# A change to a kernel

A Trainium2 kernel in raw Bass. Each change is traced through the code before it is run; then its result is given, and at the end why.

## The inputs

From the reference program:

~~~python
D_MODEL = 1024
BATCH = 1
SEQ = 1024
DEPTH = 1
MIX_WIDTH = D_MODEL
ATT_WIDTH = MIX_WIDTH // 2
SSD_WIDTH = MIX_WIDTH - ATT_WIDTH
DA_HEADS = 4
DA_HEAD_DIM = ATT_WIDTH // (2 * DA_HEADS)
DA_V_DIM = 2 * DA_HEAD_DIM
ROPE_THETA = 10000.0
Q_BLOCK = 128
SSD_HEAD_DIM = 64
SSD_HEADS = SSD_WIDTH // SSD_HEAD_DIM
SSD_GROUPS = 2
SSD_STATE = 128
SSD_CONV = 4
SSD_CHUNK = 128
PEER_HEADS = 8
PEER_NKEYS = 128
PEER_EXPERTS = PEER_NKEYS * PEER_NKEYS
PEER_TOPK = 16
PEER_DKEY = 256
PEER_TOKEN_BLOCK = 128
LN_EPS = 1e-5
RMS_EPS = 1e-5
QK_COLS = DA_HEADS * 2 * DA_HEAD_DIM
V_COLS = DA_HEADS * DA_V_DIM
SSD_BC = SSD_GROUPS * SSD_STATE
CONV_CH = SSD_WIDTH + 2 * SSD_BC
SPLIT_SIZES = [QK_COLS, QK_COLS, V_COLS, SSD_WIDTH, CONV_CH, SSD_HEADS]
IN_COLS = sum(SPLIT_SIZES)
kernel_name = 'hymba_diffattn_ssd_peer_deepnorm'
~~~

The reference program's inputs, by name, type and shape:

~~~text
x: float32 [1, 1024, 1024]
positions: int32 [1, 1024]
w_in: float32 [1, 1024, 3080]
w_out: float32 [1, 1024, 1024]
lambda_q1: float32 [1, 64]
lambda_k1: float32 [1, 64]
lambda_q2: float32 [1, 64]
lambda_k2: float32 [1, 64]
subln_g: float32 [1, 128]
conv_w: float32 [1, 4, 1024]
conv_b: float32 [1, 1024]
dt_bias: float32 [1, 8]
a_log: float32 [1, 8]
d_skip: float32 [1, 8]
ssd_norm_g: float32 [1, 512]
ln1_g: float32 [1, 1024]
ln1_b: float32 [1, 1024]
peer_wq: float32 [1, 1024, 2048]
peer_keys: float32 [1, 8, 2, 128, 128]
peer_u: float32 [1, 16384, 1024]
peer_v: float32 [1, 16384, 1024]
ln2_g: float32 [1, 1024]
ln2_b: float32 [1, 1024]
~~~

## The kernel

This version passes the check below. Parts that the changes do not touch are left out, as marked.

~~~python
import math
from contextlib import ExitStack
import numpy as np
import concourse.bass as bass
from concourse import mybir
F32 = mybir.dt.float32
U32 = mybir.dt.uint32
I32 = mybir.dt.int32
ALU = mybir.AluOpType
ACT = mybir.ActivationFunctionType
AX = mybir.AxisListType
P = 128
ATT = SSD = 512
DA_HEADS = 4
DA_DIM = 64
DA_V = 128
HALF = DA_DIM // 2
SSD_HEADS = 8
SSD_DIM = 64
CONV = 4
# ... lines 21 to 28 left out
D = 1024
T = 1024
NT = T // P
KC = D // P
HEADS = 8
NKEYS = 128
DKEY = 256
TOPK = 16
SLOTS = HEADS * TOPK
RING = 8
DIAGS = 8
LAG = 2
# ... lines 41 to 48 stand in the diff
            return (to or ctx).enter_context(nc.sbuf_tensor(name, shape, dt))
        def sem(name):
            return ctx.enter_context(nc.semaphore(name))
        bank = [ctx.enter_context(nc.psum_tensor(f"bank{i}", [P, 512], F32)) for i in range(4)]
        wide = [ctx.enter_context(nc.psum_tensor(f"wide{i}", [P, 1024], F32)) for i in range(2)]
        bank += [w[:, i * 512:(i + 1) * 512] for w in wide for i in range(2)]
# ... lines 55 to 66 stand in the diff
        minus_lam = sb("minus_lam", [P, 1])
        const_ready = sem("const_ready")
        w_out_in = sem("w_out_in")
# ... lines 70 to 75 stand in the diff
        cw = sb("cw", [P, KC, CONV], to=scan)
        cb = sb("cb", [P, KC], to=scan)
# ... lines 78 to 80 left out
        lam_exp = sb("lam_exp", [P, 2], to=scan)
        pos_i = sb("pos_i", [P, NT], I32, to=scan)
# ... lines 83 to 89 stand in the diff
        per_head = [P, NT, SSD_HEADS]
        xs = sb("xs", [P, SSD], to=scan)
# ... lines 92 to 120 left out
        trig_ready = sem("trig_ready")
# ... lines 122 to 153 left out
        XT, BC, L, YO, ST, YD = bank[2], bank[3], bank[4], bank[5], bank[6], bank[7]
        flat = "p c h -> p (c h)"
# ... lines 156 to 164 left out
        with nc.Block() as block:
# ... lines 166 to 211 left out
            def _(pe):
# ... lines 213 to 259 left out
                for n, (kind, _) in enumerate(blocks):
# ... lines 261 to 287 left out
                    if n == 1:
                        pe.wait_ge(dt_in, 16).then_inc(dt_in, -16)
                        for t in range(NT):
                            for c in range(KC):
                                last = mm.matmul(BC[:, t * SSD_HEADS:(t + 1) * SSD_HEADS], xt[:, c, t * P:(t + 1) * P],
# ... lines 293 to 297 left out
            def _(act):
# ... lines 299 to 301 left out
                act.dma_start(cw[:], conv_w).then_inc(small_in, 16)
                act.dma_start(cb[:], conv_b).then_inc(small_in, 16)
                act.dma_start(w_dt[:], w_in[:, 3072:3072 + SSD_HEADS].rearrange("(c p) n -> p c n", p=P)).then_inc(dt_in, 16)
                for dst, src in ((bias_dt, dt_bias), (log_a, a_log), (skip, d_skip), (norm_g, ssd_norm_g)):
                    act.dma_start(dst[:], src.partition_broadcast(P)).then_inc(vecs_in, 16)
                for free in (*bank_free, xt_free, l_free):
                    act.sem_inc(free, 1)
# ... lines 309 to 315 stand in the diff
                    act.wait_ge(conv_ready, 1).then_inc(conv_ready, -1)
                    act_.activation(xbc[:, ch, CONV - 1:], conv[:], ACT.Silu, bias=cb[:, ch:ch + 1])
                    act.drain().then_inc(conv_free, 1)
                def evacuate(dst, func, group):
                    act.wait_ge(act_group, 1).then_inc(act_group, -1)
                    act_.activation(dst, bank[group % 2][:], func).then_inc(bank_free[group % 2], 1)
                for ch in range(KC):
                    for half in range(2):
                        at = CONV - 1 + half * 512
# ... lines 325 to 381 left out
            def _(dve):
# ... lines 383 to 392 left out
                full = [P, NT, HALF]
# ... lines 394 to 400 stand in the diff
                    dve.drain()
# ... lines 402 to 539 left out
        probs = sb("probs", [P, 3, 2, T])
        wt = sb("wt", [P, 2, NT, P])
        xtile = sb("xtile", [P, D])
        res = sb("res", [P, D])
        x1 = sb("x1", [P, D])
        x1t = sb("x1t_out", [P, KC, P])
        g1 = sb("g1", [P, D])
        b1 = sb("b1", [P, D])
# ... lines 548 to 553 stand in the diff
        av = sb("av", [P, DA_HEADS])
        ar = sb("ar", [P, DA_HEADS])
        stats = sb("stats1", [P, 2, 6])
# ... lines 557 to 562 stand in the diff
        mx_ready = [sem(f"mx_ready{i}") for i in range(2)]
        probs_ready = sem("probs_ready")
        w_ready = sem("w_ready")
        t_done = [sem(f"t_done{i}") for i in range(2)]
        t_free = [sem(f"t_free{i}") for i in range(2)]
# ... lines 568 to 576 left out
        op_free = sem("op_free")
# ... lines 578 to 585 left out
        x1t_ready = sem("x1t_ready")
# ... lines 587 to 593 stand in the diff
        with nc.Block() as block:
            @block.sync
# ... lines 596 to 602 stand in the diff
                    sp.dma_start(x1_dram[t * P:(t + 1) * P, :], x1[:]).then_inc(x1_landed, 16)
                    sp.wait_ge(x1t_ready, 1).then_inc(x1t_ready, -1)
                    sp.dma_start(x1t_dram[t * P:(t + 1) * P, :], x1t[:].rearrange("p c n -> p (c n)")).then_inc(x1t_landed, 16)
                sp.wait_ge(x1_landed, 16).then_inc(x1_landed, -16)
# ... lines 607 to 612 stand in the diff
                        pool.tensor_tensor(ar[:], av[:], half_neg[:], ALU.pow).then_inc(ar_ready, 1)
                    if tail(n, 10) is not None:
# ... lines 615 to 617 left out
            def _(pe):
                pe.wait_ge(w_out_in, 32)
                def scores(n):
                    t, h = divmod(n, DA_HEADS)
                    keys = (t + 1) * P
                    for c in range(2):
                        rows = slice(c * DA_DIM, (c + 1) * DA_DIM)
                        pe.wait_ge(sc_free[c], 1).then_inc(sc_free[c], -1)
                        for k0 in range(0, keys, 512):
                            k1 = min(keys, k0 + 512)
                            diagonal = k1 == keys
                            last = mm.matmul(SC[c][:, k0:k1], q_t[rows, h, t * P:(t + 1) * P], k_t[rows, h, k0:k1],
                                             start=True, stop=not diagonal)
                            if diagonal:
                                last = mm.matmul(SC[c][:, k1 - P:k1], ident[:], mask_qk[:], start=False, stop=True)
                        last.then_inc(sc_done[c], 1)
# ... lines 634 to 644 stand in the diff
                        pe.wait_ge(pv_free, 1).then_inc(pv_free, -1)
                    pe.wait_ge(wt_ready, 1).then_inc(wt_ready, -1)
                    for k in range(t + 1):
                        last = mm.matmul(PV[:, h * P:(h + 1) * P], wt[:, n % 2, k, :], val[:, k, h * P:(h + 1) * P],
                                         start=(k == 0), stop=(k == t))
                    if h == DA_HEADS - 1:
                        last.then_inc(pv_done, 1)
# ... lines 652 to 689 stand in the diff
                        for c in range(2):
# ... lines 691 to 693 left out
                            act.drain().then_inc(sc_free[c], 1)
                        act.sem_inc(probs_ready, 1)
# ... lines 696 to 706 stand in the diff
                        act_.activation(att[:], PV[:], ACT.Copy)
# ... lines 708 to 733 stand in the diff
                for n in range(last_step + 1):
                    if n < items:
                        keys = (n // DA_HEADS + 1) * P
                        for c in range(2):
                            dve.wait_ge(sc_done[c], 1).then_inc(sc_done[c], -1)
# ... lines 739 to 742 left out
                    if 1 <= n < items + 1:
                        m = n - 1
                        keys = (m // DA_HEADS + 1) * P
# ... lines 746 to 784 left out
                    if tail(n, 11) is not None:
# ... lines 786 to 790 left out
                        vec.tensor_tensor(x1[:], x1[:], g1[:], ALU.mult)
                        dve.drain()
# ... lines 793 to 798 stand in the diff
    dve.drain()
# ... lines 800 to 803 left out
    vec.tensor_scalar(tmp, tmp, -0.5, 1.5, ALU.mult, ALU.add)
# ... lines 805 to 811 stand in the diff
        def ps(name, shape):
            return ctx.enter_context(nc.psum_tensor(name, shape, F32))
        def sem(name):
            return ctx.enter_context(nc.semaphore(name))
        wq = sb("wq", [P, KC, HEADS * DKEY])
        keys = sb("keys", [P, HEADS * 2 * NKEYS])
# ... lines 818 to 822 left out
        b2 = sb("b2", [P, D])
# ... lines 824 to 830 stand in the diff
        coef_v = sb("coef_v", [P, 2, TOPK])
        dots = sb("dots", [P, 2, TOPK])
        gelu = sb("gelu", [P, 2, TOPK])
        rsum = sb("rsum", [P, 1])
        zero = sb("zero2", [P, 512])
# ... lines 836 to 858 stand in the diff
        var = sb("var2", [P, 1])
# ... lines 860 to 862 left out
        q_ps = ps("q_ps", [P, 512])
        qt_ps = ps("qt_ps", [P, 512])
        sc_ps = ps("sc_ps", [P, 512])
        weights_in = sem("weights_in2")
# ... lines 867 to 877 left out
        ids_ready = sem("ids_ready")
        q_done = sem("q_done")
        q_copied = sem("q_copied")
        qt_done = sem("qt_done")
        qt_copied = sem("qt_copied")
        sc_done = sem("sc_done")
        sc_free = sem("sc_free")
        top_ready = sem("top_ready")
        top_free = sem("top_free")
# ... lines 887 to 898 left out
        consts = sem("consts2")
# ... lines 900 to 906 stand in the diff
            body(NT, False, True, True)
            body(NT + 1, False, False, True)
        def groups(eng, more, ended, sums, group, turn):
# ... lines 910 to 912 left out
            if more:
                with eng.Fori(1, HEADS // 2) as half:
                    for par in range(2):
                        group(half * 2 + par, par, sums)
# ... lines 917 to 925 stand in the diff
                    sp.dma_start(x1t_sel[:].rearrange("p c n -> p (c n)"),
                                 x1t_dram[bass.ds(r * P, P), :]).then_inc(sel_in, 16)
                if u:
                    sp.wait_ge(xu_free, 1).then_inc(xu_free, -1)
                    sp.dma_start(x1_u[:], x1_dram[bass.ds((r - 1) * P, P), :]).then_inc(xu_in, 16)
# ... lines 931 to 940 stand in the diff
            round_(NT + 1, False, False, True)
# ... lines 942 to 948 stand in the diff
            for m, diagonal in ((ident, 1.0), (alpha_ident, ALPHA)):
                pool.affine_select(out=m[:], in_=m[:], compare_op=ALU.not_equal, fill=diagonal, base=0,
                                   pattern=[[-1, P]], channel_multiplier=1).then_inc(consts, 1)
# ... lines 952 to 955 left out
            def round_(r, sel, u, ended):
                def group(g, par, v):
                    if u:
                        pool.wait_ge(ids_ready, 1).then_inc(ids_ready, -1)
                        pool.tensor_copy(ids_u[:, par, :], ids_all[:, bass.ds(((r - 1) * HEADS + g) * TOPK, TOPK)])\
                            .then_inc(pool_step, 1)
                        pool.wait_ge(pool_step, 1).then_inc(pool_step, -1)
                    if v:
                        pool.tensor_copy(ids_v[:, par, :], ids_all[:, bass.ds(((r - 1) * HEADS + g - LAG) * TOPK, TOPK)])\
                            .then_inc(pool_step, 1)
                        pool.wait_ge(pool_step, 1).then_inc(pool_step, -1)
                    for j in range(TOPK):
                        slot = j % RING
                        if u:
                            pool.wait_ge(u_free, 1).then_inc(u_free, -1)
                            gather(u_ring, slot, peer_u, ids_u, par, j, u_landed)
                        if v:
                            pool.wait_ge(v_free, 1).then_inc(v_free, -1)
                            gather(v_ring, slot, peer_v, ids_v, par, j, v_landed)
                if u or ended:
                    groups(pool, u, ended, u, group, lambda: None)
            rounds(pool, round_)
        @block.tensor
        def _(pe):
# ... lines 980 to 989 stand in the diff
                            last = nc.tensor.matmul(acc[c][:], zero[:, 0:P], zero[:], start=False, stop=True, skip_group_check=True)
                        last.then_inc(acc_done, 1)
                    if u:
                        pe.wait_ge(xu_for_pe, 1).then_inc(xu_for_pe, -1)
                        pe.wait_ge(acc_free, 1).then_inc(acc_free, -1)
                        for c in range(2):
                            last = nc.tensor.matmul(acc[c][:], alpha_ident[:], x1_u[:, c * 512:(c + 1) * 512],
                                                    start=True, stop=False, skip_group_check=True)
                        last.then_inc(opened, 1)
                def group(g, par, v):
# ... lines 1000 to 1012 left out
                    if sel:
                        for c in range(KC):
                            last = nc.tensor.matmul(q_ps[:, 0:DKEY], x1t_sel[:, c, :], wq[:, c, bass.ds(g * DKEY, DKEY)],
                                                    start=(c == 0), stop=(c == KC - 1))
                        last.then_inc(q_done, 1)
                    if v:
                        add_rows(4, 8)
# ... lines 1020 to 1026 stand in the diff
                    if sel:
# ... lines 1028 to 1034 stand in the diff
                        add_rows(12, 16)
                groups(pe, sel or u, ended, u, group, turn)
            rounds(pe, round_)
        @block.scalar
        def _(act):
            act.sem_inc(sel_free, 1)
            act.sem_inc(top_free, 1)
            act.wait_ge(consts, 3)
            def round_(r, sel, u, ended):
                def turn():
                    if ended:
                        act.wait_ge(var_ready, 1).then_inc(var_ready, -1)
                        nc.scalar.activation(std[:], var[:], ACT.Sqrt).then_inc(std_ready, 1)
                def group(g, par, v):
                    def diagonals(j0, j1):
                        for j in range(j0, j1):
                            act.wait_ge(diag_free, 1).then_inc(diag_free, -1)
                            nc.scalar.activation(diag[:, j % DIAGS, :], ident[:], ACT.Copy,
                                                 scale=coef_v[:, par, j:j + 1]).then_inc(diag_ready, 1)
                    if v:
                        act.wait_ge(coef_ready, 1).then_inc(coef_ready, -1)
                        nc.scalar.activation(coef_v[:, par, :], coef_all[:, bass.ds(((r - 1) * HEADS + g - LAG) * TOPK, TOPK)], ACT.Copy)
                        act.drain()
# ... lines 1058 to 1075 stand in the diff
                groups(act, sel or u, ended, u, group, turn)
                if sel:
                    act.sem_inc(sel_free, 1)
            rounds(act, round_)
        @block.vector
        def _(dve):
            vec = nc.vector
            dve.sem_inc(u_free, RING)
            dve.sem_inc(sc_free, 1)
            dve.sem_inc(xu_free, 1)
            dve.sem_inc(acc_free, 1)
            dve.sem_inc(diag_free, DIAGS - 1)
# ... lines 1088 to 1143 stand in the diff
                    dve.sem_inc(xu_for_pe, 1)
                if isinstance(r, int) and r == NT:
                    dve.wait_ge(top_free, 1).then_inc(top_free, -1)
                def group(g, par, v):
# ... lines 1148 to 1154 stand in the diff
                                                     ALU.mult, ALU.add, dots[:, par, j:j + 1]).then_inc(u_free, 1)
                    if u:
                        dve.drain().then_inc(dots_ready, 1)
                        at = bass.ds(((r - 1) * HEADS + g) * TOPK, TOPK)
# ... lines 1159 to 1187 left out
                if u:
                    dve.wait_ge(opened, 1).then_inc(opened, -1)
                    dve.sem_inc(xu_free, 1)
            rounds(dve, round_)
_INS = ['x', 'x_t', 'positions', 'w_in', 'w_out', 'lambda_q1', 'lambda_k1', 'lambda_q2', 'lambda_k2', 'subln_g', 'conv_w',
        'conv_b', 'dt_bias', 'a_log', 'd_skip', 'ssd_norm_g', 'ln1_g', 'ln1_b', 'peer_wq', 'peer_keys', 'peer_u', 'peer_v',
        'ln2_g', 'ln2_b']
def build(nc, x, x_t, positions, w_in, w_out, lambda_q1, lambda_k1, lambda_q2, lambda_k2, subln_g, conv_w, conv_b, dt_bias,
# ... lines 1196 to 1204 stand in the diff
    a = {name: np.asarray(v)[0] for name, v in inputs.items()}
# ... lines 1206 to 1219 left out
~~~

## The check

Each version is built for the chip and then run in the instruction-level simulator with its race detector on. The run must end, and the outputs must be finite and agree with the reference within bounds. A version can fail by a data race, a semaphore race, a deadlock, NaN or inf, wrong values, a read of memory that it has not written, or a refusal by the build. The simulator fills memory that was never written with NaN and refuses most reads of bytes that still belong to an earlier tile. The race detector takes semaphore waits and drains, with what follows from them, as order. Queue order serves between TensorE's matmuls and transposes, except in the row-tile case below; on another engine it does not order a compute instruction's write after an earlier compute instruction's read, whatever the distance. It also counts as data races, when nothing orders them, two engines on one PSUM bank and 32-partition quadrant, reads included; two matmuls from different row tiles of one tiling mode into one bank and quadrant; and two Pool instructions in which different Q7 cores both read or both write the same 16 partitions, the cores being counted from each operand's start partition. A wait on an engine's compute instruction covers its earlier compute instructions. Most reads of SBUF or PSUM bytes last written under another tensor's name are refused, padding included.

## Change 1, to the kernel above

~~~diff
--- before.py
+++ after.py
@@ -41,8 +41,76 @@
 ALPHA = 2.0 ** 0.25
 LN_EPS = 1e-5
 NEG = -3.0e38
+class Choice:
+    def __init__(self, sb, tag):
+        def buf(name, shape, dt=F32):
+            return sb(name + tag, shape, dt)
+        self.q_sb = buf("q_sb", [P, DKEY])
+        self.qt_sb = buf("qt_sb", [P, 2, P])
+        self.val = buf("val", [P, 2, TOPK])
+        self.idx = buf("idx", [P, 2, TOPK], U32)
+        self.idx_f = buf("idx_f", [P, 2, TOPK])
+        self.work = buf("work", [P, 2, NKEYS])
+        self.cand = buf("cand", [P, TOPK, TOPK])
+        self.cand2 = buf("cand2", [P, TOPK * TOPK])
+        self.top = buf("top", [P, TOPK])
+        self.neg_max = buf("neg_max", [P, 1])
+        self.pos = buf("pos", [P, TOPK], U32)
+        self.ab = buf("ab", [P, 2, TOPK], U32)
+        self.ab_f = buf("ab_f", [P, 2, TOPK])
+        self.onehot = buf("onehot", [P, 2, TOPK, TOPK])
+        self.picked = buf("picked", [P, 2, TOPK])
+        self.iota16 = buf("iota16", [P, TOPK])
+        self.iota_i = buf("iota_i", [P, TOPK], I32)
+def choose_experts(vec, dve, b, scores, ids, sc_done, sc_free, top_free, top_ready):
+    dve.wait_ge(sc_done, 1).then_inc(sc_done, -1)
+    for c in range(2):
+        s = scores[:, c * NKEYS:(c + 1) * NKEYS]
+        vec.max(b.val[:, c, 0:8], s)
+    dve.drain()
+    for c in range(2):
+        s = scores[:, c * NKEYS:(c + 1) * NKEYS]
+        vec.max_index(b.idx[:, c, 0:8], b.val[:, c, 0:8], s)
+        vec.match_replace(b.work[:, c, :], b.val[:, c, 0:8], s, NEG)
+    dve.drain().then_inc(sc_free, 1)
+    for c in range(2):
+        vec.max(b.val[:, c, 8:16], b.work[:, c, :])
+    dve.drain()
+    for c in range(2):
+        vec.max_index(b.idx[:, c, 8:16], b.val[:, c, 8:16], b.work[:, c, :])
+    vec.tensor_tensor(b.cand[:], b.val[:, 0, :].unsqueeze(2).broadcast_to([P, TOPK, TOPK]),
+                      b.val[:, 1, :].unsqueeze(1).broadcast_to([P, TOPK, TOPK]), ALU.add)
+    dve.drain()
+    vec.tensor_copy(b.idx_f[:], b.idx[:])
+    dve.wait_ge(top_free, 1).then_inc(top_free, -1)
+    flat = b.cand[:].rearrange("p a b -> p (a b)")
+    vec.max(b.top[:, 0:8], flat)
+    dve.drain()
+    vec.max_index(b.pos[:, 0:8], b.top[:, 0:8], flat)
+    vec.match_replace(b.cand2[:], b.top[:, 0:8], flat, NEG)
+    dve.drain()
+    vec.max(b.top[:, 8:16], b.cand2[:])
+    vec.tensor_scalar(b.neg_max[:], b.top[:, 0:1], -1.0, None, ALU.mult)
+    dve.drain().then_inc(top_ready, 1)
+    vec.max_index(b.pos[:, 8:16], b.top[:, 8:16], b.cand2[:])
+    dve.drain()
+    vec.tensor_scalar(b.ab[:, 0, :], b.pos[:], 4, None, ALU.logical_shift_right)
+    vec.tensor_scalar(b.ab[:, 1, :], b.pos[:], TOPK - 1, None, ALU.bitwise_and)
+    dve.drain()
+    vec.tensor_copy(b.ab_f[:], b.ab[:])
+    dve.drain()
+    full = [P, 2, TOPK, TOPK]
+    vec.tensor_tensor(b.onehot[:], b.ab_f[:].unsqueeze(3).broadcast_to(full),
+                      b.iota16[:].unsqueeze(1).unsqueeze(1).broadcast_to(full), ALU.is_equal)
+    dve.drain()
+    vec.tensor_tensor(b.onehot[:], b.onehot[:], b.idx_f[:].unsqueeze(2).broadcast_to(full), ALU.mult)
+    dve.drain()
+    vec.tensor_reduce(b.picked[:], b.onehot[:], AX.X, ALU.add)
+    dve.drain()
+    return vec.scalar_tensor_tensor(out=ids, in0=b.picked[:, 0, :],
+                             scalar=float(NKEYS), in1=b.picked[:, 1, :], op0=ALU.mult, op1=ALU.add)
 def build_mixer(nc, x, x_t, positions, w_in, w_out, lambdas, subln_g, conv_w, conv_b, dt_bias, a_log,
-                d_skip, ssd_norm_g, ln1_g, ln1_b, x1_dram, x1t_dram):
+                d_skip, ssd_norm_g, ln1_g, ln1_b, x1_dram, x1t_dram, peer_wq, keys_t, ids_first, exp_first):
     vec, act_, mm = nc.vector, nc.scalar, nc.tensor
     with ExitStack() as ctx:
         def sb(name, shape, dt=F32, to=None):
@@ -55,12 +123,10 @@
         ident = sb("ident", [P, P])
         upper = sb("upper", [P, P])
         ones = sb("ones", [P, P])
-        mask_sl = sb("mask_sl", [P, 4, P])
         mask_qk = sb("mask_qk", [P, P])
         q_t = sb("q_t", [P, DA_HEADS, T])
         k_t = sb("k_t", [P, DA_HEADS, T])
         val = sb("val1", [P, NT, ATT])
-        xt = sb("xt", [P, KC, T])
         w_ring = sb("w_ring", [P, 2, KC, 512])
         half_neg = sb("half_neg", [P, 4])
         lam = sb("lam", [P, 1])
@@ -70,6 +136,8 @@
         z = sb("z", [P, NT, SSD])
         step = sem("pool_step1")
         scan = ExitStack()
+        mask_sl = sb("mask_sl", [P, 4, P], to=scan)
+        xt = sb("xt", [P, KC, T], to=scan)
         xbc = sb("xbc", [P, KC, CONV - 1 + T], to=scan)
         dt_raw = sb("dt_raw", [P, NT * SSD_HEADS], to=scan)
         w_dt = sb("w_dt", [P, KC, SSD_HEADS], to=scan)
@@ -83,7 +151,7 @@
         pos_f = sb("pos_f", [P, NT], to=scan)
         freq = sb("freq", [P, HALF], to=scan)
         ang = sb("ang", [P, NT, HALF], to=scan)
-        turns = sb("turns", [P, 2, NT, HALF], to=scan)
+        whole = sb("whole", [P, NT, HALF], to=scan)
         trig = sb("trig", [P, 2, NT, HALF], to=scan)
         roped = sb("roped", [P, 2, ATT], to=scan)
         prod = sb("prod", [P, 2, ATT // 2], to=scan)
@@ -309,7 +377,7 @@
                 act.wait_ge(small_in, 16 * 7)
                 act.wait_ge(vecs_in, 64)
                 act.wait_ge(turns_ready, 1).then_inc(turns_ready, -1)
-                act_.activation(trig[:], turns[:], ACT.Sin).then_inc(trig_ready, 1)
+                act_.activation(trig[:], trig[:], ACT.Sin).then_inc(trig_ready, 1)
                 act.wait_ge(lam_ready, 1).then_inc(lam_ready, -1)
                 act_.activation(lam_exp[:], lam_dot[:], ACT.Exp).then_inc(lam_exped, 1)
                 def smooth(ch):
@@ -394,7 +462,7 @@
                 vec.tensor_tensor(ang[:], pos_f[:].unsqueeze(2).broadcast_to(full), freq[:].unsqueeze(1).broadcast_to(full), ALU.mult)
                 dve.drain()
                 for i, quarter in enumerate((0.25, 0.0)):
-                    t, n = turns[:, i], trig[:, i]
+                    t, n = trig[:, i], whole[:]
                     vec.tensor_scalar(n, ang[:], 1 / TURN, quarter, ALU.mult, ALU.add)
                     dve.drain()
                     vec.tensor_scalar(n, n, ROUND, None, ALU.add)
@@ -548,6 +616,7 @@
         att = sb("att", [P, ATT])
         att_sq = sb("att_sq", [P, ATT])
         sub_g = sb("sub_g", [P, DA_V])
+        mix_t = sb("mix_t", [P, KC, P])
         mx = sb("mx", [P, 2, 2])
         rsum = sb("rsum1", [P, 3, 2])
         rinv = sb("rinv", [P, 2])
@@ -557,6 +626,21 @@
         mv = sb("mv1", [P, 2])
         var = sb("var1", [P, 1])
         rstd = sb("rstd1", [P, 1])
+        b = Choice(sb, "_first")
+        x1t_first = sb("x1t_first", [P, KC, P])
+        wq_head = sb("wq_head", [P, 2, KC, DKEY])
+        keys_head = sb("keys_head", [P, 2, DKEY])
+        wq_in = [sem(f"wq_in{i}") for i in range(2)]
+        wq_free = sem("wq_free")
+        x1t_first_ready = sem("x1t_first_ready")
+        q_done = sem("q_done1")
+        q_copied = sem("q_copied1")
+        qt_done = sem("qt_done1")
+        qt_copied = sem("qt_copied1")
+        head_scored = sem("head_scored")
+        top_free = sem("top_free1")
+        top_ready = sem("top_ready1")
+        iota_ready = sem("iota_ready")
         norm_in = sem("norm_in")
         sc_done = [sem(f"sc_done{i}") for i in range(2)]
         sc_free = [sem(f"sc_free{i}1") for i in range(2)]
@@ -587,7 +671,11 @@
         x1t_landed = sem("x1t_landed")
         SC, TP, PV, OP = wide, bank[0:2], bank[2], bank[3]
         items = NT * DA_HEADS
-        last_step = items - 1 + 12
+        CHOICE = 15
+        last_step = CHOICE + DA_HEADS * (HEADS - 1) + 3
+        def choice(n, lag):
+            g, rest = divmod(n - CHOICE - lag, DA_HEADS)
+            return g if rest == 0 and 0 <= g < HEADS else None
         def tail(n, lag):
             t, rest = divmod(n - lag, DA_HEADS)
             return t if rest == 0 and 0 <= t < NT else None
@@ -596,7 +684,16 @@
             def _(sp):
                 for dst, src in ((g1, ln1_g), (b1, ln1_b), (sub_g, subln_g)):
                     sp.dma_start(dst[:], src.partition_broadcast(P)).then_inc(norm_in, 16)
+                def load_head(g):
+                    sp.dma_start(wq_head[:, g % 2, :, :],
+                                 peer_wq[:, g * DKEY:(g + 1) * DKEY].rearrange("(c p) n -> p c n", p=P)).then_inc(wq_in[g % 2], 16)
+                    sp.dma_start(keys_head[:, g % 2, :], keys_t[:, g * DKEY:(g + 1) * DKEY]).then_inc(wq_in[g % 2], 16)
+                for g in range(2):
+                    load_head(g)
                 for t in range(NT):
+                    if t >= 2:
+                        sp.wait_ge(wq_free, 1).then_inc(wq_free, -1)
+                        load_head(t)
                     sp.wait_ge(xtile_free, 1).then_inc(xtile_free, -1)
                     sp.dma_start(xtile[:], x[t * P:(t + 1) * P, :]).then_inc(xtile_in, 16)
                     sp.wait_ge(x1_ready, 1).then_inc(x1_ready, -1)
@@ -607,6 +704,7 @@
                 sp.wait_ge(x1t_landed, 16).then_inc(x1t_landed, -16)
             @block.gpsimd
             def _(pool):
+                pool.iota(b.iota_i[:], [[1, TOPK]], base=0, channel_multiplier=0).then_inc(iota_ready, 1)
                 for n in range(last_step + 1):
                     if tail(n, 7) is not None:
                         pool.wait_ge(av_ready, 1).then_inc(av_ready, -1)
@@ -634,11 +732,11 @@
                 def turn(n):
                     t = n // DA_HEADS
                     pe.wait_ge(w_ready, 1).then_inc(w_ready, -1)
-                    for b in range(t // 4 + 1):
-                        pe.wait_ge(t_free[b], 1).then_inc(t_free[b], -1)
-                        for k in range(4 * b, min(4 * b + 4, t + 1)):
-                            last = mm.transpose(TP[b][:, (k % 4) * P:(k % 4 + 1) * P], probs[:, n % 3, 0, k * P:(k + 1) * P], ident[:])
-                        last.then_inc(t_done[b], 1)
+                    for h2 in range(t // 4 + 1):
+                        pe.wait_ge(t_free[h2], 1).then_inc(t_free[h2], -1)
+                        for k in range(4 * h2, min(4 * h2 + 4, t + 1)):
+                            last = mm.transpose(TP[h2][:, (k % 4) * P:(k % 4 + 1) * P], probs[:, n % 3, 0, k * P:(k + 1) * P], ident[:])
+                        last.then_inc(t_done[h2], 1)
                 def weigh(n):
                     t, h = divmod(n, DA_HEADS)
                     if h == 0:
@@ -652,38 +750,59 @@
                 for n in range(last_step + 1):
                     if n < items:
                         scores(n)
+                    if (g := choice(n, 0)) is not None:
+                        if g == 0:
+                            pe.wait_ge(x1t_first_ready, 1)
+                        pe.wait_ge(wq_in[g % 2], 32).then_inc(wq_in[g % 2], -32)
+                        pe.wait_ge(op_free, 1).then_inc(op_free, -1)
+                        for c in range(KC):
+                            last = mm.matmul(OP[:, 0:DKEY], x1t_first[:, c, :], wq_head[:, g % 2, c, :],
+                                             start=(c == 0), stop=(c == KC - 1))
+                        last.then_inc(q_done, 1)
+                    if choice(n, 1) is not None:
+                        pe.wait_ge(q_copied, 1).then_inc(q_copied, -1)
+                        for c in range(2):
+                            last = mm.transpose(OP[:, DKEY + c * P:DKEY + (c + 1) * P], b.q_sb[:, c * P:(c + 1) * P], ident[:])
+                        last.then_inc(qt_done, 1)
+                    if (g := choice(n, 2)) is not None:
+                        pe.wait_ge(qt_copied, 1).then_inc(qt_copied, -1)
+                        for c in range(2):
+                            last = mm.matmul(OP[:, c * NKEYS:(c + 1) * NKEYS], b.qt_sb[:, c, :],
+                                             keys_head[:, g % 2, c * NKEYS:(c + 1) * NKEYS], start=True, stop=True)
+                        last.then_inc(head_scored, 1)
                     if 2 <= n < items + 2:
                         turn(n - 2)
                     if 3 <= n < items + 3:
                         weigh(n - 3)
                     if tail(n, 9) is not None:
                         pe.wait_ge(att_ready, 1).then_inc(att_ready, -1)
-                        for b, src in ((0, att[:]), (1, z[:, tail(n, 9), :])):
-                            pe.wait_ge(t_free[b], 1).then_inc(t_free[b], -1)
+                        for h2, src in ((0, att[:]), (1, z[:, tail(n, 9), :])):
+                            pe.wait_ge(t_free[h2], 1).then_inc(t_free[h2], -1)
                             for i in range(4):
-                                last = mm.transpose(TP[b][:, i * P:(i + 1) * P], src[:, i * P:(i + 1) * P], ident[:])
-                            last.then_inc(t_done[b], 1)
+                                last = mm.transpose(TP[h2][:, i * P:(i + 1) * P], src[:, i * P:(i + 1) * P], ident[:])
+                            last.then_inc(t_done[h2], 1)
                     if (t := tail(n, 10)) is not None:
                         pe.wait_ge(mix_ready, 1).then_inc(mix_ready, -1)
                         for half in range(2):
                             pe.wait_ge(op_free, 1).then_inc(op_free, -1)
                             for c in range(KC):
-                                last = mm.matmul(OP[:], xt[:, c, t * P:(t + 1) * P], w_ring[:, half, c, :],
+                                last = mm.matmul(OP[:], mix_t[:, c, :], w_ring[:, half, c, :],
                                                  start=(c == 0), stop=(c == KC - 1))
                             last.then_inc(op_done, 1)
                     if tail(n, 12) is not None:
                         pe.wait_ge(x1_turn, 1).then_inc(x1_turn, -1)
-                        for b in range(2):
-                            pe.wait_ge(t_free[b], 1).then_inc(t_free[b], -1)
+                        for h2 in range(2):
+                            pe.wait_ge(t_free[h2], 1).then_inc(t_free[h2], -1)
                             for i in range(4):
-                                at = (4 * b + i) * P
-                                last = mm.transpose(TP[b][:, i * P:(i + 1) * P], x1[:, at:at + P], ident[:])
-                            last.then_inc(t_done[b], 1)
+                                at = (4 * h2 + i) * P
+                                last = mm.transpose(TP[h2][:, i * P:(i + 1) * P], x1[:, at:at + P], ident[:])
+                            last.then_inc(t_done[h2], 1)
             @block.scalar
             def _(act):
                 for s in (*t_free, *sc_free, pv_free):
                     act.sem_inc(s, 1)
                 act.sem_inc(x1t_landed, 16)
+                act.sem_inc(top_free, 1)
                 for n in range(last_step + 1):
                     if n < items:
                         keys = (n // DA_HEADS + 1) * P
@@ -696,11 +815,11 @@
                     if 2 <= n < items + 2:
                         m = n - 2
                         t = m // DA_HEADS
-                        for b in range(t // 4 + 1):
-                            k0, k1 = 4 * b, min(4 * b + 4, t + 1)
-                            act.wait_ge(t_done[b], 1).then_inc(t_done[b], -1)
-                            act_.activation(wt[:, m % 2, k0:k1, :].rearrange("p k n -> p (k n)"), TP[b][:, 0:(k1 - k0) * P], ACT.Copy)
-                            act.drain().then_inc(t_free[b], 1)
+                        for h2 in range(t // 4 + 1):
+                            k0, k1 = 4 * h2, min(4 * h2 + 4, t + 1)
+                            act.wait_ge(t_done[h2], 1).then_inc(t_done[h2], -1)
+                            act_.activation(wt[:, m % 2, k0:k1, :].rearrange("p k n -> p (k n)"), TP[h2][:, 0:(k1 - k0) * P], ACT.Copy)
+                            act.drain().then_inc(t_free[h2], 1)
                         act.sem_inc(wt_ready, 1)
                     if tail(n, 6) is not None:
                         act.wait_ge(pv_done, 1).then_inc(pv_done, -1)
@@ -708,26 +827,41 @@
                         act.drain().then_inc(pv_free, 1)
                         act.sem_inc(att_copied, 1)
                     if (t := tail(n, 9)) is not None:
-                        for b in range(2):
-                            act.wait_ge(t_done[b], 1).then_inc(t_done[b], -1)
-                            act_.activation(xt[:, 4 * b:4 * b + 4, t * P:(t + 1) * P], TP[b][:].rearrange("p (i n) -> p i n", i=4),
-                                            ACT.Copy)
-                            act.drain().then_inc(t_free[b], 1)
+                        for h2 in range(2):
+                            act.wait_ge(t_done[h2], 1).then_inc(t_done[h2], -1)
+                            act_.activation(mix_t[:, 4 * h2:4 * h2 + 4, :].rearrange("p i n -> p (i n)"), TP[h2][:], ACT.Copy)
+                            act.drain().then_inc(t_free[h2], 1)
                         act.sem_inc(mix_ready, 1)
                     if tail(n, 12) is not None:
                         act.wait_ge(x1t_landed, 16).then_inc(x1t_landed, -16)
-                        for b in range(2):
-                            act.wait_ge(t_done[b], 1).then_inc(t_done[b], -1)
-                            act_.activation(x1t[:, 4 * b:4 * b + 4, :].rearrange("p i n -> p (i n)"), TP[b][:], ACT.Copy)
-                            act.drain().then_inc(t_free[b], 1)
+                        for h2 in range(2):
+                            act.wait_ge(t_done[h2], 1).then_inc(t_done[h2], -1)
+                            act_.activation(x1t[:, 4 * h2:4 * h2 + 4, :].rearrange("p i n -> p (i n)"), TP[h2][:], ACT.Copy)
+                            if n == 12:
+                                act_.activation(x1t_first[:, 4 * h2:4 * h2 + 4, :].rearrange("p i n -> p (i n)"), TP[h2][:], ACT.Copy)
+                            act.drain().then_inc(t_free[h2], 1)
+                        if n == 12:
+                            act.sem_inc(x1t_first_ready, 1)
                         act.sem_inc(x1t_ready, 1)
                         act.sem_inc(x1_free, 1)
+                    if choice(n, 0) is not None:
+                        act.wait_ge(q_done, 1).then_inc(q_done, -1)
+                        act_.activation(b.q_sb[:], OP[:, 0:DKEY], ACT.Copy).then_inc(q_copied, 1)
+                    if choice(n, 1) is not None:
+                        act.wait_ge(qt_done, 1).then_inc(qt_done, -1)
+                        act_.activation(b.qt_sb[:].rearrange("p c n -> p (c n)"), OP[:, DKEY:DKEY + 2 * P], ACT.Copy).then_inc(qt_copied, 1)
+                    if (g := choice(n, 3)) is not None:
+                        act.wait_ge(top_ready, 1).then_inc(top_ready, -1)
+                        act_.activation(exp_first[:, g * TOPK:(g + 1) * TOPK], b.top[:], ACT.Exp,
+                                        bias=b.neg_max[:, 0:1]).then_inc(top_free, 1)
             @block.vector
             def _(dve):
                 dve.sem_inc(op_free, 1)
                 dve.sem_inc(xtile_free, 1)
                 dve.sem_inc(x1_free, 1)
                 dve.sem_inc(x1_landed, 16)
+                dve.wait_ge(iota_ready, 1)
+                vec.tensor_copy(b.iota16[:], b.iota_i[:])
                 dve.wait_ge(norm_in, 48)
                 vec.tensor_scalar(sub_g[:], sub_g[:], 1.0 - LAMBDA_INIT, None, ALU.mult)
                 dve.drain()
@@ -793,6 +927,9 @@
                         vec.tensor_tensor(x1[:], x1[:], b1[:], ALU.add)
                         dve.drain().then_inc(x1_ready, 1)
                         dve.sem_inc(x1_turn, 1)
+                    if (g := choice(n, 2)) is not None:
+                        choose_experts(vec, dve, b, OP, ids_first[:, g * TOPK:(g + 1) * TOPK], head_scored, op_free, top_free, top_ready)
+                        dve.sem_inc(wq_free, 1)
 def refine_rsqrt(nc, dve, out, var, std, tmp):
     vec = nc.vector
     vec.reciprocal(out, std)
@@ -805,7 +942,7 @@
     dve.drain()
     vec.tensor_tensor(out, out, tmp, ALU.mult)
     dve.drain()
-def build_experts(nc, x1_dram, x1t_dram, peer_wq, keys_t, peer_u, peer_v, ln2_g, ln2_b, out):
+def build_experts(nc, x1_dram, x1t_dram, ids_first, exp_first, peer_wq, keys_t, peer_u, peer_v, ln2_g, ln2_b, out):
     with ExitStack() as ctx:
         def sb(name, shape, dt=F32):
             return ctx.enter_context(nc.sbuf_tensor(name, shape, dt))
@@ -824,7 +961,6 @@
         y = sb("y", [P, D])
         ids_all = sb("ids_all", [P, NT * SLOTS], U32)
         exp_all = sb("exp_all", [P, NT * SLOTS])
-        sum_all = sb("sum_all", [P, NT * HEADS])
         coef_all = sb("coef_all", [P, NT * SLOTS])
         ids_u = sb("ids_u", [P, 2, TOPK], U32)
         ids_v = sb("ids_v", [P, 2, TOPK], U32)
@@ -836,23 +972,7 @@
         diag = sb("diag", [P, DIAGS, P])
         ident = sb("ident2", [P, P])
         alpha_ident = sb("alpha_ident", [P, P])
-        q_sb = sb("q_sb", [P, DKEY])
-        qt_sb = sb("qt_sb", [P, 2, P])
-        val = sb("val", [P, 2, TOPK])
-        idx = sb("idx", [P, 2, TOPK], U32)
-        idx_f = sb("idx_f", [P, 2, TOPK])
-        work = sb("work", [P, 2, NKEYS])
-        cand = sb("cand", [P, TOPK, TOPK])
-        cand2 = sb("cand2", [P, TOPK * TOPK])
-        top = sb("top", [P, TOPK])
-        neg_max = sb("neg_max", [P, 1])
-        pos = sb("pos", [P, TOPK], U32)
-        ab = sb("ab", [P, 2, TOPK], U32)
-        ab_f = sb("ab_f", [P, 2, TOPK])
-        onehot = sb("onehot", [P, 2, TOPK, TOPK])
-        picked = sb("picked", [P, 2, TOPK])
-        iota16 = sb("iota16", [P, TOPK])
-        iota_i = sb("iota_i", [P, TOPK], I32)
+        b = Choice(sb, "_later")
         stats = sb("stats", [P, 2, 6])
         mv = sb("mv", [P, 2])
         rstd = sb("rstd", [P, 1])
@@ -900,7 +1020,6 @@
         zero_ready = sem("zero_ready")
         pool_step = sem("pool_step")
         def rounds(eng, body):
-            body(0, True, False, False)
             body(1, True, True, False)
             with eng.Fori(2, NT) as r:
                 body(r, True, True, True)
@@ -917,9 +1036,6 @@
         block = ctx.enter_context(nc.Block())
         @block.sync
         def _(sp):
-            sp.dma_start(keys[:], keys_t).then_inc(weights_in, 16)
-            for c in range(KC):
-                sp.dma_start(wq[:, c, :], peer_wq[c * P:(c + 1) * P, :]).then_inc(weights_in, 16)
             def round_(r, sel, u, ended):
                 if sel:
                     sp.wait_ge(sel_free, 1).then_inc(sel_free, -1)
@@ -931,10 +1047,12 @@
                 if ended:
                     sp.wait_ge(y_ready, 1).then_inc(y_ready, -1)
                     sp.dma_start(out[bass.ds((r - 2) * P, P), :], y[:]).then_inc(y_free, 16)
-            round_(0, True, False, False)
+            round_(1, True, True, False)
+            sp.dma_start(keys[:], keys_t).then_inc(weights_in, 16)
+            for c in range(KC):
+                sp.dma_start(wq[:, c, :], peer_wq[c * P:(c + 1) * P, :]).then_inc(weights_in, 16)
             sp.dma_start(g2[:], ln2_g.partition_broadcast(P)).then_inc(ln2_in, 16)
             sp.dma_start(b2[:], ln2_b.partition_broadcast(P)).then_inc(ln2_in, 16)
-            round_(1, True, True, False)
             with sp.Fori(2, NT) as r:
                 round_(r, True, True, True)
             round_(NT, False, True, True)
@@ -942,7 +1060,7 @@
             sp.wait_ge(y_free, 16)
         @block.gpsimd
         def _(pool):
-            pool.iota(iota_i[:], [[1, TOPK]], base=0, channel_multiplier=0).then_inc(consts, 1)
+            pool.iota(b.iota_i[:], [[1, TOPK]], base=0, channel_multiplier=0).then_inc(consts, 1)
             pool.memset(ident[:], 0.0).then_inc(pool_step, 1)
             pool.memset(alpha_ident[:], 0.0).then_inc(pool_step, 1)
             pool.wait_ge(pool_step, 2).then_inc(pool_step, -2)
@@ -980,10 +1098,11 @@
             pe.sem_inc(v_free, RING)
             pe.wait_ge(consts, 3)
             pe.wait_ge(zero_ready, 1)
-            pe.wait_ge(weights_in, 16 * (KC + 1))
             def round_(r, sel, u, ended):
                 if sel:
                     pe.wait_ge(sel_in, 16).then_inc(sel_in, -16)
+                if isinstance(r, int) and sel:
+                    pe.wait_ge(weights_in, 16 * (KC + 1))
                 def turn():
                     if ended:
                         for c in range(2):
@@ -1020,7 +1139,7 @@
                     if sel:
                         pe.wait_ge(q_copied, 1).then_inc(q_copied, -1)
                         for c in range(2):
-                            last = nc.tensor.transpose(qt_ps[:, c * P:(c + 1) * P], q_sb[:, c * P:(c + 1) * P], ident[:])
+                            last = nc.tensor.transpose(qt_ps[:, c * P:(c + 1) * P], b.q_sb[:, c * P:(c + 1) * P], ident[:])
                         last.then_inc(qt_done, 1)
                     if v:
                         add_rows(8, 12)
@@ -1028,7 +1147,7 @@
                         pe.wait_ge(qt_copied, 1).then_inc(qt_copied, -1)
                         pe.wait_ge(sc_free, 1).then_inc(sc_free, -1)
                         for c in range(2):
-                            last = nc.tensor.matmul(sc_ps[:, c * NKEYS:(c + 1) * NKEYS], qt_sb[:, c, :],
+                            last = nc.tensor.matmul(sc_ps[:, c * NKEYS:(c + 1) * NKEYS], b.qt_sb[:, c, :],
                                                     keys[:, bass.ds(g * 2 * NKEYS + c * NKEYS, NKEYS)], start=True, stop=True)
                         last.then_inc(sc_done, 1)
                     if v:
@@ -1058,18 +1177,18 @@
                         diagonals(0, 8)
                     if sel:
                         act.wait_ge(q_done, 1).then_inc(q_done, -1)
-                        nc.scalar.activation(q_sb[:], q_ps[:, 0:DKEY], ACT.Copy).then_inc(q_copied, 1)
+                        nc.scalar.activation(b.q_sb[:], q_ps[:, 0:DKEY], ACT.Copy).then_inc(q_copied, 1)
                     if v:
                         diagonals(8, 12)
                     if sel:
                         act.wait_ge(qt_done, 1).then_inc(qt_done, -1)
-                        nc.scalar.activation(qt_sb[:].rearrange("p c n -> p (c n)"), qt_ps[:, 0:2 * P], ACT.Copy).then_inc(qt_copied, 1)
+                        nc.scalar.activation(b.qt_sb[:].rearrange("p c n -> p (c n)"), qt_ps[:, 0:2 * P], ACT.Copy).then_inc(qt_copied, 1)
                     if v:
                         diagonals(12, 16)
                     if sel:
                         act.wait_ge(top_ready, 1).then_inc(top_ready, -1)
-                        nc.scalar.activation(exp_all[:, bass.ds((r * HEADS + g) * TOPK, TOPK)], top[:], ACT.Exp,
-                                             bias=neg_max[:, 0:1]).then_inc(top_free, 1)
+                        nc.scalar.activation(exp_all[:, bass.ds((r * HEADS + g) * TOPK, TOPK)], b.top[:], ACT.Exp,
+                                             bias=b.neg_max[:, 0:1]).then_inc(top_free, 1)
                     if u:
                         act.wait_ge(dots_ready, 1).then_inc(dots_ready, -1)
                         nc.scalar.activation(gelu[:, par, :], dots[:, par, :], ACT.Gelu).then_inc(gelu_ready, 1)
@@ -1088,56 +1207,11 @@
             dve.sem_inc(y_free, 16)
             vec.memset(zero[:], 0.0).then_inc(zero_ready, 1)
             dve.wait_ge(consts, 3)
-            vec.tensor_copy(iota16[:], iota_i[:])
+            vec.tensor_copy(b.iota16[:], b.iota_i[:])
+            vec.tensor_copy(ids_all[:, 0:SLOTS], ids_first[:])
+            vec.tensor_copy(exp_all[:, 0:SLOTS], exp_first[:])
             dve.drain()
-            def choose(r, g):
-                dve.wait_ge(sc_done, 1).then_inc(sc_done, -1)
-                for c in range(2):
-                    s = sc_ps[:, c * NKEYS:(c + 1) * NKEYS]
-                    vec.max(val[:, c, 0:8], s)
-                dve.drain()
-                for c in range(2):
-                    s = sc_ps[:, c * NKEYS:(c + 1) * NKEYS]
-                    vec.max_index(idx[:, c, 0:8], val[:, c, 0:8], s)
-                    vec.match_replace(work[:, c, :], val[:, c, 0:8], s, NEG)
-                dve.drain().then_inc(sc_free, 1)
-                for c in range(2):
-                    vec.max(val[:, c, 8:16], work[:, c, :])
-                dve.drain()
-                for c in range(2):
-                    vec.max_index(idx[:, c, 8:16], val[:, c, 8:16], work[:, c, :])
-                vec.tensor_tensor(cand[:], val[:, 0, :].unsqueeze(2).broadcast_to([P, TOPK, TOPK]),
-                                  val[:, 1, :].unsqueeze(1).broadcast_to([P, TOPK, TOPK]), ALU.add)
-                dve.drain()
-                vec.tensor_copy(idx_f[:], idx[:])
-                dve.wait_ge(top_free, 1).then_inc(top_free, -1)
-                flat = cand[:].rearrange("p a b -> p (a b)")
-                vec.max(top[:, 0:8], flat)
-                dve.drain()
-                vec.max_index(pos[:, 0:8], top[:, 0:8], flat)
-                vec.match_replace(cand2[:], top[:, 0:8], flat, NEG)
-                dve.drain()
-                vec.max(top[:, 8:16], cand2[:])
-                vec.tensor_scalar(neg_max[:], top[:, 0:1], -1.0, None, ALU.mult)
-                dve.drain().then_inc(top_ready, 1)
-                vec.max_index(pos[:, 8:16], top[:, 8:16], cand2[:])
-                dve.drain()
-                vec.tensor_scalar(ab[:, 0, :], pos[:], 4, None, ALU.logical_shift_right)
-                vec.tensor_scalar(ab[:, 1, :], pos[:], TOPK - 1, None, ALU.bitwise_and)
-                dve.drain()
-                vec.tensor_copy(ab_f[:], ab[:])
-                dve.drain()
-                full = [P, 2, TOPK, TOPK]
-                vec.tensor_tensor(onehot[:], ab_f[:].unsqueeze(3).broadcast_to(full),
-                                  iota16[:].unsqueeze(1).unsqueeze(1).broadcast_to(full), ALU.is_equal)
-                dve.drain()
-                vec.tensor_tensor(onehot[:], onehot[:], idx_f[:].unsqueeze(2).broadcast_to(full), ALU.mult)
-                dve.drain()
-                vec.tensor_reduce(picked[:], onehot[:], AX.X, ALU.add)
-                dve.drain()
-                vec.scalar_tensor_tensor(out=ids_all[:, bass.ds((r * HEADS + g) * TOPK, TOPK)], in0=picked[:, 0, :],
-                                         scalar=float(NKEYS), in1=picked[:, 1, :], op0=ALU.mult, op1=ALU.add)\
-                    .then_inc(ids_ready, 1)
+            dve.sem_inc(ids_ready, HEADS)
             def round_(r, sel, u, ended):
                 if u:
                     dve.wait_ge(xu_in, 16).then_inc(xu_in, -16)
@@ -1148,7 +1222,8 @@
                     for j in range(TOPK):
                         slot = j % RING
                         if sel and j == 13:
-                            choose(r, g)
+                            choose_experts(vec, dve, b, sc_ps, ids_all[:, bass.ds((r * HEADS + g) * TOPK, TOPK)],
+                                           sc_done, sc_free, top_free, top_ready).then_inc(ids_ready, 1)
                         if u:
                             dve.wait_ge(u_landed[slot], (((r - 1) * HEADS + g) * (TOPK // RING) + j // RING + 1) * 16)
                             vec.tensor_tensor_reduce(u_ring[:, slot, :], u_ring[:, slot, :], x1_u[:], 1.0, 0.0,
@@ -1196,9 +1271,10 @@
           a_log, d_skip, ssd_norm_g, ln1_g, ln1_b, peer_wq, peer_keys, peer_u, peer_v, ln2_g, ln2_b, out):
     x1_dram = nc.dram_tensor("x1_rows", (T, D), F32).ap()
     x1t_dram = nc.dram_tensor("x1_tiles_t", (T, D), F32).ap()
-    build_mixer(nc, x, x_t, positions, w_in, w_out, (lambda_q1, lambda_k1, lambda_q2, lambda_k2), subln_g, conv_w, conv_b,
-                dt_bias, a_log, d_skip, ssd_norm_g, ln1_g, ln1_b, x1_dram, x1t_dram)
-    build_experts(nc, x1_dram, x1t_dram, peer_wq, peer_keys, peer_u, peer_v, ln2_g, ln2_b, out)
+    with nc.sbuf_tensor("ids_first", [P, SLOTS], U32) as ids_first, nc.sbuf_tensor("exp_first", [P, SLOTS], F32) as exp_first:
+        build_mixer(nc, x, x_t, positions, w_in, w_out, (lambda_q1, lambda_k1, lambda_q2, lambda_k2), subln_g, conv_w, conv_b,
+                    dt_bias, a_log, d_skip, ssd_norm_g, ln1_g, ln1_b, x1_dram, x1t_dram, peer_wq, peer_keys, ids_first, exp_first)
+        build_experts(nc, x1_dram, x1t_dram, ids_first, exp_first, peer_wq, peer_keys, peer_u, peer_v, ln2_g, ln2_b, out)
 def kernel(**inputs):
     import concourse.bacc as _bacc
     from concourse.bass_utils import run_bass_kernel_spmd as _run
~~~

### Trace

1. The hunks, in order.
- New `Choice` buffers and `choose_experts`; `build_mixer` gains `peer_wq`, `keys_t`, `ids_first`, `exp_first`.
- `mask_sl` and `xt` move to `scan`. `turns` (2 KiB) becomes `whole` (1 KiB), and Sin runs in place on `trig`.
- Second mixer block: adds `mix_t`, `x1t_first`, `wq_head`, `keys_head`, a `Choice` and semaphores. `last_step` is now 15+28+3 = 46.
- SP loads heads; Pool writes `iota_i`; PE, ACT and DVE get choice stages on OP (`bank[3]`); `b` loops are renamed `h2`; `xt` becomes `mix_t`.
- Experts: `sum_all`, the own choice buffers and `body(0, ...)` go. Weights load after round 1's loads. `ids_all` and `exp_all` columns 0 to 127 are copied from the first block, and `ids_ready` starts at 8.
- `build` opens `ids_first` and `exp_first` around both phases.

2. Does OP, now shared, collide? `tail(n, 10)` uses it at n = 10, 14, ..., 38; choice g uses it at n = 15+4g, 16+4g and 17+4g. Trip g=0: PE at n=15 passes `op_free`, which DVE gives back after evacuating n=14's second half, and writes columns 0:256. ACT reads them and increments `q_copied`. PE at 16 waits for that before transposing into 256:512; ACT reads and signals `qt_copied`. PE at 17 waits, then overwrites 0:256. DVE waits `head_scored`, and `dve.drain().then_inc(sc_free, 1)`, with `op_free` passed as `sc_free`, releases the bank. PE at 18 waits `op_free` in the half loop. Each handover has a wait, and no two engines hold the bank together. Starting a matmul clears bits only, not the finished columns beside it, per the Trainium skill's PSUM page, and nothing there is still accumulating.

3. Deadlock across the steps? ACT's choice stages end its iteration; at 15 they need PE's `q_done` of 15, issued before PE's turn(13). PE at 16 needs ACT's end of 15, whose earlier waits (turn 13) precede it on PE. PE at 17 needs ACT's end of 16, which needs PE's tail-12 transposes of 16, also earlier. DVE's choice at 17 needs PE's score of 17. ACT at 18 waits `top_ready` from 17. `top_free` starts at 1; g=1 at n=21 consumes ACT's increment from 18. No cycle. The last trip, g=7, runs at 43, 44, 45, 46, inside `last_step`; tail 12 of t=7 is at 40.

4. SP's new wait: at t=2 `sp.wait_ge(wq_free, 1)` stands before the `xtile` load. The increment comes from DVE at n=17; the residual for t=2 is added to OP's result, made by PE at n=18. At t=7 the sixth increment comes at n=37, with the result at 38. The exact `xtile_in` line is left out, but the row meets the projection no sooner than that. Before its t=2 wait SP needs `x1t_ready` for t=1, from ACT n=16, which needs no later load.

5. Slots of `wq_head`: load_head(2) overwrites slot 0 after `wq_free` for g=0, behind `head_scored`, whose matmul follows all q matmuls of g=0 on PE; `keys_head` is covered by the same wait. `wq_in[0]` gets 16+16 for one head, is waited at 32 and reduced by 32 before the next load into that slot starts. The DMA page's warning about two transfers sharing a count does not bite, since the wait takes the full sum of both.

6. First writers. `x1t_first` is written in both halves by ACT at n=12, drained, then `x1t_first_ready`; PE waits at n=15. `mix_t` halves are drained before `mix_ready`; the rewrite at n=17 follows `t_done`, from PE instructions after the n=14 matmuls. `iota16` follows `iota_ready` and is drained with `sub_g`. `val`, `idx`, `pos` and `top` have both halves written before whole reads. `q_sb` and `qt_sb` rewrites follow `qt_done` and the next `q_done`, both later on PE than the reads.

7. Inside `choose_experts`, does a rewrite meet an earlier DVE read? `picked` is read by the unreleased last instruction; the next call drains many times before writing it. `neg_max` and `top` are read by ACT, and `top_free` guards them. The operands match the removed `choose`, with OP in place of `sc_ps`: one PSUM tensor input per instruction.

8. Does a single `whole` race between i=0 and i=1? Formerly n was a different `trig[:, i]` each trip. Now i=1 writes `whole` by `vec.tensor_scalar(n, ang[:], ...)`, and needs a drain after i=0's last read of n. The tail of that loop is left out; the printed part drains after each dependent write. The point stays open. The in-place Sin stands behind `turns_ready` and reads and writes the same elements.

9. Space. The scan phase trades 1024 bytes of `turns` for `ids_first` plus `exp_first`, 512 each: level. The second block loses 34 KiB of `xt` and `mask_sl` and gains 16384+4096+4096+2048 and about 8.2 KiB of `Choice`, near 34 KiB. The total cannot be formed.

10. Experts: `ids_ready` is raised by 8 after `dve.drain()`, then by 8 in each of rounds 1 to 7, 64 in all; Pool takes 8 in rounds 1 to 8, 64. All increments come from DVE, so the k-th take follows the k-th id. The id copy is exact, and ids stay under 16384. `exp_all` row 0 is DVE-written and drained. `top_free`: 1+56 given, 56+1 taken.

11. Weights: SP issues round 1's `x1t_sel` and `x1_u`, then nine loads; PE waits 144 in the only integer round with `sel`, r=1, before its groups. SP's `sel_free` for r=2 comes after those loads are issued, so nothing waits in a ring. `x1t_sel` for tile 0 is not needed, since its choice is already in `ids_first`. Removing `sum_all` leaves no printed reader.

12. Weighing: every printed handover closes. The riskiest new access is DVE's read of OP beside PE's next projection, closed by `dve.drain().then_inc(sc_free, 1)` and PE's `op_free` wait. The residual doubt is the unseen end of the `whole` loop, which would give a data race. The forecast is a pass.

Verdict before the run: it passes the check (chance of passing: 75 in 100).

### Result

The version passed the check.

## Why change 1 passed

A near version failed with a data race:

~~~text
RaceCondition: Single-core race (core 0)
WRITE(keys_head) without proper synchronization with prior op READ(keys_head) which is PE instruction #925, but this WRITE is only synchronized with PE instructions through #918. The current op is SDMA packets on HWDGE queue of SP (qSPDynamicHW) engines 0,1,2,3,4,5,6,7,8,9,10,11,12,13,14,15 (#37 on engine 0).
Prior Instruction I-2511 :  PE Matmult out=[dt.float32@bank3_set:[[512, 128], [1, 128]]] in=[dt.float32@keys_head_set:[[512, 128], [1, 128]], dt.float32@qt_sb_first_set:[[256, 128], [1, 128]]] start_tensor_calc=True stop_tensor_calc=True tile_size=(128, 128) tile_position=(0, 0) 
[cut]
~~~

From that version to this one:

~~~diff
--- before.py
+++ after.py
@@ -771,5 +771,4 @@
                                              keys_head[:, g % 2, c * NKEYS:(c + 1) * NKEYS], start=True, stop=True)
                         last.then_inc(head_scored, 1)
-                        pe.sem_inc(wq_free, 1)
                     if 2 <= n < items + 2:
                         turn(n - 2)
@@ -931,4 +930,5 @@
                     if (g := choice(n, 2)) is not None:
                         choose_experts(vec, dve, b, OP, ids_first[:, g * TOPK:(g + 1) * TOPK], head_scored, op_free, top_free, top_ready)
+                        dve.sem_inc(wq_free, 1)
 def refine_rsqrt(nc, dve, out, var, std, tmp):
     vec = nc.vector
~~~

The easiest place to break is the reuse of `wq_head` and `keys_head`. They have two slots, `g % 2`, and SP refills a slot with `load_head(t)` after `sp.wait_ge(wq_free, 1)`. The last readers of the slot are PE's score matmuls, which take `keys_head[:, g % 2, ...]` and end with `last.then_inc(head_scored, 1)`.

The line that keeps it right is `dve.sem_inc(wq_free, 1)`. It stands after `choose_experts`, whose first line is `dve.wait_ge(sc_done, 1)` with `head_scored` passed as `sc_done`. So `wq_free` rises only after a count attached to the last matmul, and that covers the earlier PE reads of both buffers.

The near version put `pe.sem_inc(wq_free, 1)` directly after those matmuls. A bare increment is not attached to any matmul. The Trainium skill's PSUM page states the rule: the sequencer waits for earlier instructions to be dispatched, not completed, so such an increment is no completion signal.

The message fits and names the pair: `WRITE(keys_head)` by SDMA on `qSPDynamicHW` against `READ(keys_head)` by PE instruction #925, I-2511, with the write ordered only through #918. The two versions differ only in where `wq_free` is raised. Which head's load was #37 is not printed. A chip run of either version is not run.

The trace in hindsight. The forecast was right. Step 5 decided it: the reload comes "after `wq_free` for g=0, behind `head_scored`", which is the order the near version lacked. Step 12 ranked another access, DVE's read of OP, as the riskiest, and did not mention `wq_free`.

Step 9 is false in one number: "about 8.2 KiB of `Choice`". The printed shapes sum to 8196 bytes, 8.0 KiB; the sum with 26624 bytes is 34820, so "near 34 KiB" stands.

Step 8 rested on left-out lines for the end of the `whole` loop; the pass settles in the simulator that no race was found there, and that the space of step 9 sufficed. Steps 2 and 4 also leaned on left-out lines, for DVE's return of `op_free` and its use of `xtile`.

To carry over. When a change adds a buffer that a DMA refills after TensorE reads, check that the freeing increment is attached to the last matmul, a later one or a PE drain, or follows a wait on a count so attached, and is not a bare `sem_inc` on the PE queue with no such wait or drain before it.
